# A change to a kernel

A Trainium2 kernel in raw Bass. Each change is traced through the code before it is run; then its result is given, and at the end why.

## The inputs

From the reference program:

~~~python
D_MODEL = 1024
BATCH = 1
SEQ = 512
DEPTH = 2
CHUNK = 64
Q_BLOCK = 128
EPS = 1e-6
D_PLE = 256
D_FF = 2816
A_HEADS = 8
A_KV_HEADS = 2
A_HEAD_DIM = 64
A_WINDOW = 128
A_WINDOW_CHUNKS = A_WINDOW // CHUNK
S5_CH = 256
S5_GROUP = 16
S5_GROUPS = S5_CH // S5_GROUP
S5_STATE = 64
C_HEADS = 8
C_HEAD_DIM = 64
C_Q_RANK = 256
C_KV_RANK = 128
IDX_HEADS = 4
IDX_DIM = 64
TOPK_MAX = 256
D_HEADS = 4
D_HEAD_DIM = 64
EV_WIDTHS = (A_HEADS * A_HEAD_DIM, A_KV_HEADS * A_HEAD_DIM, A_KV_HEADS * A_HEAD_DIM, S5_CH)
EV_IN = A_HEADS * A_HEAD_DIM + 2 * A_KV_HEADS * A_HEAD_DIM + S5_CH
EV_OUT = A_HEADS * A_HEAD_DIM + S5_CH
OD_WIDTHS = (C_Q_RANK, C_KV_RANK, IDX_DIM, IDX_HEADS,
             2 * D_HEADS * D_HEAD_DIM, 2 * D_HEADS * D_HEAD_DIM, 2 * D_HEADS * D_HEAD_DIM)
OD_IN = C_Q_RANK + C_KV_RANK + IDX_DIM + IDX_HEADS + 6 * D_HEADS * D_HEAD_DIM
OD_OUT = C_HEADS * C_HEAD_DIM + 2 * D_HEADS * D_HEAD_DIM
kernel_name = 'hybrid_streaming_encoder'
~~~

The reference program's inputs, by name, type and shape:

~~~text
x: float32 [1, 512, 1024]
p: float32 [2, 1, 512, 256]
norms: float32 [2, 4, 1024]
ffn_w_gate: float32 [2, 2, 1024, 2816]
ffn_w_up: float32 [2, 2, 1024, 2816]
ffn_w_down: float32 [2, 2, 2816, 1024]
ple_w_gate: float32 [2, 1024, 1024]
ple_w_proj: float32 [2, 256, 1024]
ev_w_in: float32 [1, 1024, 1024]
ev_w_out: float32 [1, 768, 1024]
a_sinks: float32 [1, 8]
s5_lam_re: float32 [1, 16, 64]
s5_lam_im: float32 [1, 16, 64]
s5_log_dt: float32 [1, 16]
s5_b_re: float32 [1, 16, 64, 16]
s5_b_im: float32 [1, 16, 64, 16]
s5_c_re: float32 [1, 16, 16, 64]
s5_c_im: float32 [1, 16, 16, 64]
s5_d: float32 [1, 16, 16]
s5_w_glu: float32 [1, 256, 256]
od_w_in: float32 [1, 1024, 1988]
od_w_out: float32 [1, 1024, 1024]
c_q_norm: float32 [1, 256]
c_kv_norm: float32 [1, 128]
c_w_uq: float32 [1, 256, 512]
c_w_uk: float32 [1, 128, 8, 64]
c_w_uv: float32 [1, 128, 8, 64]
c_w_qidx: float32 [1, 256, 256]
d_lam_q1: float32 [1, 64]
d_lam_k1: float32 [1, 64]
d_lam_q2: float32 [1, 64]
d_lam_k2: float32 [1, 64]
d_head_norm: float32 [1, 128]
final_norm: float32 [1024]
~~~

## The kernel

This version passes the check below. Parts that the changes do not touch are left out, as marked.

~~~python
from contextlib import ExitStack
import math
import concourse.bass as bass
from concourse import mybir
F32 = mybir.dt.float32
F32R = mybir.dt.float32r
I32 = mybir.dt.int32
ACT = mybir.ActivationFunctionType
ALU = mybir.AluOpType
AX_X = mybir.AxisListType.X
MULT, ADD, SUB = ALU.mult, ALU.add, ALU.subtract
P = 128
D = 1024
T = 512
FF = 2816
KD = D // P
NF = FF // P
# ... lines 18 to 25 left out
HD = 64
# ... lines 27 to 39 left out
FFN_UP, FFN_DOWN = 2 * NF, NF
PLAINS = (6, 4, 6, 4)
PLAIN_BANKS = ((0, 1), (2, 3), (5, 6), (0, 1), (2, 3), (0, 1))
SQUARED = (2, 6)
FAST_BEFORE = tuple(sum(NF - p for p in PLAINS[:f]) for f in range(4))
# ... lines 45 to 50 left out
STARTS = tuple(sum(LENGTHS[:i]) for i in range(len(LENGTHS) + 1))
# ... lines 52 to 56 left out
CHOOSING = tuple(m for m in range(NQ) if (m + 1) * QB > KEEP)
# ... lines 58 to 60 left out
D_UNITS = 4 * NQ
# ... lines 62 to 70 left out
SELECTS = {4: 1, 6: 1, 7: 5, 8: 5, 9: 4, 10: 4, 11: 4, 12: 3, 13: 4, 14: 1}
# ... lines 72 to 95 left out
def encoder(nc, A, out):
    with ExitStack() as ctx:
# ... lines 98 to 105 left out
        act_hi, at_hi = sb("act_hi", [P, NF * T], F32R)
        act_lo, at_lo = sb("act_lo", [P, NF * T], F32R)
# ... lines 108 to 127 left out
        def over(name, shape, where, dt=F32):
            return nc.alloc_sbuf_tensor_at(name, shape, dt, offset=where)
        free_hi, free_lo = at_hi + 8 * tile_bytes, at_lo + 8 * tile_bytes
# ... lines 131 to 135 left out
        prob = [over(f"prob{i}", [P, HEADS, P], a)
                for i, a in enumerate((free_lo + 24576, at_hi + 8192))]
# ... lines 138 to 142 left out
        sc_re = over("sc_re", [P, S5_J, S5_C], at_hi + 6 * tile_bytes)
        sc_im = over("sc_im", [P, S5_J, S5_C], at_hi + 7 * tile_bytes)
# ... lines 145 to 154 left out
        c_re = over("c_re", [P, S5_J, S5_P, S5_L], at_hi)
        c_im = over("c_im", [P, S5_J, S5_P, S5_L], at_hi + 4096)
        w_re = over("w_re", [P, S5_J, P], at_hi + 8192)
# ... lines 158 to 189 left out
        guess = over("guess", [P, 2, T], at_hi)
        guess_sq = over("guess_sq", [P, 2, T], at_hi + 2 * tile_bytes)
# ... lines 192 to 197 left out
                for m, a in zip(CHOOSING, (free_lo + 18432, free_lo + 16384, free_lo + 14336))]
        lam_vec = over("lam_vec", [P, 4, HD], free_lo + 19456)
        work = over("work", [P, T], free_lo + 20480)
        rank = over("rank", [P, T], free_lo + 22528)
        pt = over("pt", [P, 2, T], free_lo + 24576)
        relu = over("relu", [P, IDX, T], at_lo)
        lam_prod = over("lam_prod", [P, 2, HD], at_lo + 4 * tile_bytes)
        o_d = over("o_d", [P, 4, T], at_hi + 4 * tile_bytes)
        unused = over("unused", [P, 4, T], at_lo + 4 * tile_bytes)
        q_t = over("q_t", [P, 4, T], at_x)
        k_t = over("k_t", [P, 4, T], at_x + 8192)
        v_h = over("v_h", [P, 4, T], at_x_lo)
        sm = [over(f"sm{i}", [P, T], a) for i, a in enumerate(
            (at_t1, at_t1 + 2048, at_t2, at_t2 + 2048, at_square, at_square + 2048))]
# ... lines 212 to 217 stand in the diff
        xs_hi = over("xs_hi", [P, 4, KH, HALF], at_hi + 6 * tile_bytes, F32R)
        xs_lo = over("xs_lo", [P, 4, KH, HALF], at_hi + 14 * tile_bytes, F32R)
        corner_hi = over("corner_hi", [P, KH, HALF], at_hi + 2 * tile_bytes, F32R)
        corner_lo = over("corner_lo", [P, KH, HALF], at_hi + 4 * tile_bytes, F32R)
        part_sum = over("part_sum", [P, 4, T], at_x)
        p_raw = over("p_raw", [P, PLE_K, T], at_hi)
        p_hi = over("p_hi", [P, PLE_K, T], at_hi + 2 * tile_bytes, F32R)
        p_lo = over("p_lo", [P, PLE_K, T], at_hi + 4 * tile_bytes, F32R)
        result = over("result", [P, KD, T], free_lo)
        first_sq = over("first_sq", [P, KD, T], free_lo)
        ps = ctx.enter_context(nc.psum_tensor("ps", [P, 8, T], F32))
        scratch_u = nc.dram_tensor("scratch_u", [S5_G * S5_P, S5_L, S5_C], F32).ap()
        scratch_y = nc.dram_tensor("scratch_y", [S5_G * S5_P, S5_L, S5_C], F32).ap()
        raw_loaded = [sem(f"raw_loaded{i}") for i in range(SLOTS)]
# ... lines 232 to 248 left out
        corrected = sem("corrected")
        corrections = [0]
        tile_done = sem("tile_done")
        z_ready = sem("z_ready")
        p_loaded = sem("p_loaded")
        p_hi_ready = sem("p_hi_ready")
        p_ready = sem("p_ready")
        ple_scaled = sem("ple_scaled")
        ple_gate = sem("ple_gate")
        ple_term = sem("ple_term")
        x_free = sem("x_free")
        stored = sem("stored")
        out_ready = sem("out_ready")
        end = {n: sem(f"end_{n}") for n in ("square", "sums", "std", "rstd", "diag", "spread",
                                            "copied", "gained", "out")}
# ... lines 264 to 269 stand in the diff
        tab_act = sem("tab_act")
        tab_pe = sem("tab_pe")
        tab_taps = sem("tab_taps")
        tab_zero = sem("tab_zero")
        tab_c = sem("tab_c")
        tab_moved = sem("tab_moved")
        tab_in = sem("tab_in")
        glu_loaded = sem("glu_loaded")
        pads_ready = sem("pads_ready")
        u_moved = sem("u_moved")
        u_sorted = sem("u_sorted")
        y_moved = sem("y_moved")
        s5 = {n: sem(f"s5_{n}") for n in ("x_done", "step", "state_ready", "y_done", "y_copied",
                                          "skip_done", "gelu_done", "glu_done", "gate_ready",
                                          "prod_done", "hi_ready", "lo_ready")}
# ... lines 285 to 297 left out
        def turn_of(first, j, i=0):
            return i + (first + j) // SLOTS
        def split_hi(act, first, j, i=0):
# ... lines 301 to 307 left out
        def split_lo(dve, first, j, i=0):
            if isinstance(i, int) and first + 4 * i + j >= CHUNKS:
                return
            slot = slot_of(first, j)
            dve.wait_ge(hi_ready, i * 4 + (first + j + 1))
            dve.tensor_tensor(w_lo[:, slot], raw[:, slot], w_hi[:, slot].bitcast(F32), SUB)\
               .then_inc(split_ready, 1)
        def counted(each, f, i, b, n):
            return i * (2 * each) + (each * (b - PLAINS[f] + FAST_BEFORE[f]) + n)
        def halves_of(first, b):
            turn = 2 * (first % SLOTS)
            t2 = (turn + 4) % (2 * SLOTS)
            t4 = t2 + 1 + b % 2
            return {"own": slice(turn, turn + 2), "B11": turn, "B21": turn + 1,
                    "T13": slice((turn + 2), (turn + 4)), "T1": turn + 2, "T3": turn + 3,
                    "T24": slice(t2, t4 + 1, t4 - t2), "T2": t2, "T4": t4,
# ... lines 324 to 329 stand in the diff
        def z_base(n):
            return 0 if n == 1 else EV_IN
        def tiles_before(n, k):
            return KD * (n - 1) + k + 1
        AFTER = 8
        POOL_OUT = 2
        def sums_before(n):
            return sum(KD - 1 if m == 0 else 2 * KD - 1 - GROUP * (m in SQUARED) for m in range(n))
        def squares_before(n):
            return KD + GROUP * SQUARED.index(n)
        def gained_lo(dve, n, k):
            dve.wait_ge(x_hi_ready, KD * n + k + 1)
            if n == 0:
                dve.wait_ge(h_loaded[k // 2], 16)
            dve.scalar_tensor_tensor(out=x_lo[:, k], in0=h[:, k], scalar=gains[:, n, k:k + 1],
                                     in1=x_hi[:, k].bitcast(F32), op0=MULT, op1=SUB)\
               .then_inc(x_lo_ready, 1)
        def corrected_root(dve, i, dst, mean):
# ... lines 348 to 352 left out
            return dve.scalar_tensor_tensor(out=dst[:], in0=guess_sq[:, i], scalar=1.5,
# ... lines 354 to 358 left out
        def act_low(dve, f, t):
            dve.wait_ge(ffn_sems["act_hi_ready"], t + 1 + NF * f)
# ... lines 361 to 363 left out
        def tiles_split(j):
            return range(2 if j == 0 else 4 + 2 * j, min(6 + 2 * j, NF))
        def ffn_up_dve(dve, f, n, first):
            s = ffn_sems
            plain = PLAINS[f]
            pair = plain // 2
            def gate(t):
# ... lines 371 to 373 left out
            def up(t):
                dve.wait_ge(chunk_used, first + 2 * t + 2)
                dve.tensor_tensor(t2[:, t % 2], ps[:, PLAIN_BANKS[t][1]], rstd[:], MULT)\
                   .then_inc(s["up_scaled"], 1)
            def plain_product(t):
                dve.wait_ge(s["up_scaled"], t + 1 + NF * f)
                dve.wait_ge(s["silu_done"], t + 1 + NF * f)
                dve.tensor_tensor(act_f[:, t * T:(t + 1) * T], t2[:, t % 2], t1[:, t % 2], MULT)\
                   .then_inc(s["prod_done"], 1)
            def normalised(pair):
                rows = slice(2 * pair, 2 * pair + 2)
                dve.wait_ge(fast["x_gained"], KD * f + 2 * pair + 2)
                dve.tensor_tensor(xn[:, rows], xn[:, rows],
                                  rstd[:].unsqueeze(1).to_broadcast([P, 2, T]), MULT)\
                   .then_inc(fast["x_normed"], 1)
            def weight_sums(i, b):
                slot = slot_of(first, 2 * b)
# ... lines 391 to 408 stand in the diff
                   .then_inc(fast["t_ready"], 1)
            def own_lo(i, b, which):
                slot = slot_of(first, 2 * b)
                at = halves_of(first, b)[("own", "B22")[which]]
                src = raw_half[:, 2 * slot:2 * slot + 2] if which == 0 else raw_half[:, 2 * slot + 3]
                dve.wait_ge(hi_ready, i * 4 + (first + 2 * b + which + 1))
                dve.tensor_tensor(wf_lo[:, at], src, wf_hi[:, at].bitcast(F32), SUB)\
                   .then_inc(split_ready, 1)
            def gate_left(i, b):
                dve.wait_ge(fast["product"], counted(5, f, i, b, 4))
                dve.wait_ge(fast["copied"], counted(4, f, i, b, 1))
                dve.tensor_tensor(t1[:, b % 2, 0:HALF], ps[:, banks_of(b)[1], 0:HALF],
                                  part_sum[:, 0, HALF:], ADD).then_inc(s["gate_scaled"], 1)
            def up_right(i, b):
                dve.wait_ge(fast["copied"], counted(4, f, i, b, 4))
# ... lines 424 to 429 left out
            def product(i, b):
                dve.wait_ge(s["up_scaled"], i * 2 + (b + 1) + NF * f)
                dve.wait_ge(s["silu_done"], i * 2 + (b + 1) + NF * f)
                dve.scalar_tensor_tensor(out=act_f[:, bass.ds((i * 2 + b) * T, T)],
# ... lines 434 to 452 left out
            def residual_lo(o):
                dve.wait_ge(fast["x_hi"], 7 * f + o + 1)
                if o < 4:
                    dst, src, hi = xs_lo[:, o], x_sum[:, o], xs_hi[:, o]
                elif o == 4:
                    dst, src, hi = corner_lo[:], quarter(xn, o), corner_hi[:]
                else:
                    dst, src, hi = (quarter(a, o) for a in (x_lo, xn, x_hi))
                dve.tensor_tensor(dst, src, hi.bitcast(F32), SUB).then_inc(fast["x_ready"], 1)
            def opening_tile():
                weight_sums(pair, 1)
                gate_left(pair, 0)
                own_lo(pair, 1, 0)
                sums_lo(pair, 1, 1)
                up_right(pair, 0)
                sums_lo(pair, 1, 0)
                own_lo(pair, 1, 1)
# ... lines 470 to 475 stand in the diff
                own_lo(i, b + 1, 0)
                up_right(i, b)
                sums_lo(i, b + 1, 1)
                own_lo(i, b + 1, 1)
                up_left(i, b)
                product(i, b)
            def last_tile(i, b):
                act_low(dve, f, 0)
                act_low(dve, f, 1)
                gate_left(i, b)
                split_lo(dve, first, FFN_UP)
                up_right(i, b)
                split_lo(dve, first, FFN_UP + 1)
                up_left(i, b)
                product(i, b)
            def passage_of_six():
# ... lines 492 to 498 left out
                gate(0)
                up(0)
# ... lines 501 to 509 left out
                gate(1)
                up(1)
# ... lines 512 to 515 left out
                gate(2)
                up(2)
# ... lines 518 to 525 left out
                gate(3)
                up(3)
# ... lines 528 to 532 left out
                gate(4)
                up(4)
                sums_lo(3, 0, 1)
                plain_product(4)
                gate(5)
                sums_lo(3, 0, 0)
                up(5)
# ... lines 540 to 543 left out
            def passage_of_four():
# ... lines 545 to 547 left out
                gate(0)
                up(0)
# ... lines 550 to 557 left out
                gate(1)
                up(1)
# ... lines 560 to 569 left out
                gate(2)
                up(2)
                sums_lo(2, 0, 1)
                plain_product(2)
                gate(3)
                sums_lo(2, 0, 0)
                up(3)
# ... lines 577 to 580 left out
            if plain == 6:
# ... lines 582 to 585 left out
            fast_tile(pair, 1)
            with dve.Fori(pair + 1, NF // 2 - 1, 1) as i:
                fast_tile(i, 0)
                fast_tile(i, 1)
            fast_tile(NF // 2 - 1, 0)
            last_tile(NF // 2 - 1, 1)
        def down_dve(dve, n, first, steps, q, scale, after=None, early={}, beside=(), split=0, f=None):
# ... lines 593 to 627 left out
        def ple_dve(dve, layer, n, first, last=False):
# ... lines 629 to 671 left out
        def scale_tile(dve, n, first, j, bank, dsts):
            dve.wait_ge(chunk_used, first + j + 1)
            for dst, rows in dsts:
                last = dve.tensor_tensor(dst, ps[rows, bank], rstd[rows], MULT)
# ... lines 676 to 706 left out
        def biggest(dve, i):
# ... lines 708 to 716 left out
            less, sink = (sc[:, r, i::4].unsqueeze(2).to_broadcast([P, 2, NQ])
# ... lines 718 to 794 left out
        def s5_exp(do, dve, dst, src, n):
            k, r, a = row(K_, n), row(RES, n), row(ACC, n)
            do(dve.tensor_scalar(k, src, 1.0 / math.log(2.0), ROUND, MULT, ADD))
            do(dve.tensor_scalar(k, k, ROUND, None, SUB))
            do(dve.tensor_scalar(k, k, -126.0, 127.0, ALU.max, ALU.min))
            do(dve.scalar_tensor_tensor(out=r, in0=k, scalar=-LN2[0], in1=src, op0=MULT, op1=ADD))
# ... lines 801 to 807 left out
            do(dve.tensor_tensor(dst, a, whole.bitcast(F32), MULT))
# ... lines 809 to 851 left out
        def s5_powers_dve(dve):
# ... lines 853 to 857 left out
            while n < S5_L:
                dve_cmul(dve, pw_re[:, n + 1:2 * n + 1], pw_im[:, n + 1:2 * n + 1],
                         pw_re[:, 1:n + 1], pw_im[:, 1:n + 1],
                         pw_re[:, n:n + 1].to_broadcast([P, n, S5_J]),
                         pw_im[:, n:n + 1].to_broadcast([P, n, S5_J]), [P, n, S5_J])
                n *= 2
            TAB["powers"] = count[0]
        def powers(rising):
            return [pw[:, slice(1, S5_L + 1) if rising else slice(S5_L - 1, None, -1)]
                    .rearrange("p s j -> p j s").unsqueeze(2)
                    .to_broadcast([P, S5_J, S5_P, S5_L]) for pw in (pw_re, pw_im)]
        def each_step(small):
            return small[:].unsqueeze(3).to_broadcast([P, S5_J, S5_P, S5_L])
        def s5_inputs_dve(dve):
            dve.wait_ge(tab_in, 64)
            z = [sc[:, r].unsqueeze(2).to_broadcast(FULL) for r in (ZR, ZI)]
# ... lines 874 to 887 left out
        def s5_rotor_dve(dve, n):
# ... lines 889 to 891 left out
            dve_cmul(dve, e_re[:, :, n:2 * n], e_im[:, :, n:2 * n], e_re[:, :, 0:n],
                     e_im[:, :, 0:n], sc[:, UR].unsqueeze(2).to_broadcast(size),
                     sc[:, UI].unsqueeze(2).to_broadcast(size), size)
# ... lines 895 to 898 left out
        def s5_decay_dve(dve):
            tab_do(dve, dve.tensor_copy(decay[:], sc[:, MAG8].unsqueeze(2)
                                        .to_broadcast([P, S5_J, S5_C])))
            tab_do(dve, dve.memset(decay[:, :, 0], 0.0))
        def s5_outputs_dve(dve, part):
            def do(o, a, b, op):
                tab_do(dve, dve.tensor_tensor(o, a, b, op))
            if part == 0:
                less = minus[:, 0:1].unsqueeze(2).to_broadcast(FULL)
# ... lines 908 to 953 left out
        def od_dve(dve):
# ... lines 955 to 1013 left out
            def select(count):
                for number in range(chosen[1], min(chosen[1] + count, STEPS * len(CHOOSING))):
# ... lines 1016 to 1020 left out
                    src = rest if at else scores
# ... lines 1022 to 1033 left out
                    do(dve.max(out=top, in_=src))
                    if at < ROUNDS - 1:
                        do(dve.match_replace(out=rest, in_to_replace=top, in_values=src,
# ... lines 1037 to 1041 left out
            def mask(u):
# ... lines 1043 to 1047 left out
                added = kept[CHOOSING.index(m)][:] if kind == "c" and m in CHOOSING \
# ... lines 1049 to 1051 left out
                for s in (2 * u, 2 * u + 1):
# ... lines 1053 to 1055 left out
                    dve.tensor_tensor_reduce(
                        out=sm[s % len(sm)][:, 0:keys], in0=ps[:, 2 + s % 2, 0:keys], in1=added,
# ... lines 1058 to 1086 left out
            def d_squares():
                dve.wait_ge(od_s["d_raw"], 5 * 4)
                sums = job[:, 2, 0:2 * D_UNITS:2]
                dve.tensor_tensor(stat[:, 5], sums, sums, MULT).then_inc(od_s["d_step"], 1)
# ... lines 1091 to 1121 left out
            for j in range(OD_IN):
# ... lines 1123 to 1140 left out
                for k, at in groups_of_chunk(j + 1).items():
                    ahead = min(left, at * SELECTS.get(j, 0) // 8)
                    select(ahead)
                    mask(k)
                    mix(k - 1)
                    left -= ahead
# ... lines 1147 to 1186 left out
        def _(dve):
# ... lines 1188 to 1200 left out
            down_dve(dve, 1, STARTS[0] + FFN_UP, NF // 2, 0, 0.5,
# ... lines 1202 to 1206 left out
            down_dve(dve, 3, STARTS[3] + FFN_UP, NF // 2, 2, 0.5, lambda v: embedding_lo(v, 0), f=1)
            ple_dve(dve, 0, 3, STARTS[4])
            ffn_up_dve(dve, 2, 4, STARTS[5])
            down_dve(dve, 5, STARTS[5] + FFN_UP, NF // 2, 3, 0.5, f=2)
            od_dve(dve)
            ffn_up_dve(dve, 3, 6, STARTS[8])
            down_dve(dve, 7, STARTS[8] + FFN_UP, NF // 2, 5, 0.5, lambda v: embedding_lo(v, 1), f=3)
# ... lines 1214 to 1218 left out
            dve.tensor_tensor(t1[:, 0].rearrange("p (m q) -> p m q", m=NQ),
                              ident[:].unsqueeze(1).to_broadcast(blocks),
                              stat[:, 5, 0:NQ].unsqueeze(2).to_broadcast(blocks), MULT)\
# ... lines 1222 to 1227 left out
        def _(sp):
            sp.dma_start(gains[:], A["gains"]).then_inc(gains_loaded, 16)
            for slot in range(SLOTS):
                sp.dma_start(raw[:, slot], A["weights"][slot]).then_inc(raw_loaded[slot], 16)
                if slot == 0:
                    sp.wait_ge(h_loaded[1], 16)
            sp.dma_start(s5_par[:], A["s5_par"]).then_inc(s5_loaded, 16)
            sp.dma_start(params[:], A["params"]).then_inc(param_loaded, 16)
            sp.dma_start(sc[:, SINKS], A["sinks"]).then_inc(param_loaded, 16)
            def load(place):
                sp.wait_ge(split_ready, place - SLOTS + 1)
                sp.dma_start(raw[:, place % SLOTS], A["weights"][chunk_at(place)])\
                  .then_inc(raw_loaded[place % SLOTS], 16)
            def load_turns(begin, end):
                with sp.Fori(begin, end, 1) as i:
                    for slot in range(SLOTS):
                        sp.wait_ge(split_ready, i * SLOTS + (slot - SLOTS + 1))
                        sp.dma_start(raw[:, slot], A["weights"][bass.ds(i * SLOTS + slot, 1)]
# ... lines 1246 to 1290 left out
        def sum_squares(pool, n, between=None):
            done = sums_before(n)
            for k in range(KD - 1 if n == NORMS - 1 else KD):
                if between and k == GROUP:
                    between(pool)
                pool.wait_ge(h_ready, tiles_before(n, k))
                if k == 0:
                    pool.wait_ge(ssq_ready, n)
                    pool.tensor_tensor(sumsq[:], h[:, 0], h[:, 0], MULT).then_inc(sum_step, 1)
                    done += 1
                    continue
                if n in SQUARED and k >= GROUP:
                    pool.wait_ge(squared, squares_before(n) + k - GROUP + 1)
                else:
                    pool.tensor_tensor(square[:, k % 2], h[:, k], h[:, k], MULT)\
                        .then_inc(sum_step, 1)
                    done += 1
                    pool.wait_ge(sum_step, done)
# ... lines 1309 to 1314 stand in the diff
                              (c0_im, "s5_c_im")):
                pool.dma_start(dst[:], A[name]).then_inc(tab_in, 16)
        def placed_zero(pool):
            pool.wait_ge(chunk_used, STARTS[0] + FFN_UP + NF // 2 + 6)
            pool.memset(placed[:], 0.0).then_inc(tab_zero, 1)
        def ev_pool(pool):
            pool.memset(k_pad[:, 0:CH], 0.0).then_inc(pads_ready, 1)
            pool.memset(v_pad[:, 0:CH], 0.0).then_inc(pads_ready, 1)
            pool.memset(s_re[:, :, 0:1], 0.0).then_inc(pads_ready, 1)
            pool.memset(s_im[:, :, 0:1], 0.0).then_inc(pads_ready, 1)
            for m in range(NQ):
                if m == 2:
                    pool.wait_ge(chunk_used, STARTS[2])
                    pool.dma_start(w_glu[:], A["w_glu"]).then_inc(glu_loaded, 16)
                pool.wait_ge(ev["recip"], m + 1)
                pool.tensor_tensor(prob[m % 2][:], prob[m % 2][:],
                                   stat[:, 4 + m % 2, 0:HEADS].unsqueeze(2)
                                   .to_broadcast([P, HEADS, P]), MULT).then_inc(ev["normed"], 1)
        def load_embedding(pool, layer, segment):
            pool.wait_ge(chunk_used, STARTS[segment + 1] - NF // 2 + 3)
            pool.dma_start(p_raw[:], A["pT"][layer].rearrange("(k p) t -> p k t", p=P))\
                .then_inc(p_loaded, 16)
        def od_pool(pool):
            pool.wait_ge(chunk_used, STARTS[6])
            for dst, name in ((w_qidx, "w_qidx"), (w_uq, "w_uq"), (w_uk, "w_uk"), (w_uv, "w_uv"),
                              (lam_vec, "lam_vec")):
                pool.dma_start(dst[:], A[name]).then_inc(od_s["w_loaded"], 16)
# ... lines 1342 to 1360 left out
            def d_scale(i):
                pool.wait_ge(od_s["d_rstd"], 1)
                blocks = o_d[:, i].rearrange("p (m d) -> p m d", m=NQ)
                pool.tensor_tensor(blocks, blocks, stat[:, 5, NQ * i:NQ * i + NQ].unsqueeze(2)
                                   .to_broadcast([P, NQ, P]), MULT).then_inc(od_s["d_scaled"], 1)
            for u in range(D_UNITS, UNITS):
                pool.wait_ge(od_s["c_recip"], u - D_UNITS + 1)
                for s in (2 * u, 2 * u + 1):
                    buf = sm[s % len(sm)][:, 0:keys_of(u)]
                    pool.tensor_tensor(buf, buf, job[:, 3, s:s + 1].to_broadcast([P, keys_of(u)]),
                                       MULT).then_inc(od_s["c_normed"], 1)
                if 0 <= u - D_UNITS - 5 < 4:
                    d_scale(u - D_UNITS - 5)
        @block.gpsimd
        def _(pool):
            pool.memset(eps[:], EPS).then_inc(const_ready, 1)
            pool.memset(ones[:], 1.0).then_inc(const_ready, 1)
            pool.memset(minus[:], -1.0).then_inc(const_ready, 1)
            pool.memset(ident[:], 0.0).then_inc(const_ready, 1)
            pool.wait_ge(const_ready, 4)
# ... lines 1381 to 1397 stand in the diff
            for k in range(POOL_OUT):
                pool.tensor_scalar(result[:, k], h[:, k], gains[:, 8, k:k + 1], None, MULT)\
                    .then_inc(end["gained"], 1)
            pool.wait_ge(end["copied"], 1)
            pool.wait_ge(end["gained"], POOL_OUT)
            for k in range(POOL_OUT):
                pool.tensor_tensor(result[:, k], result[:, k], rstd[:], MULT)\
                    .then_inc(end["out"], 1)
        def root(act, n):
            act.wait_ge(ssq_ready, n + 1)
            act.activation(std[:], ps[:, 3 if n in (3, 7) else 4], ACT.Sqrt, bias=eps[:, 0:1],
                           scale=1.0 / D).then_inc(std_ready, 1)
        def latent_guesses(act):
            latent = ((std, 1.0 / (2 * P)), (sumsq, 1.0 / P))
# ... lines 1412 to 1427 left out
        def act_high(act, f, t, first=None):
            span = slice(t * T, (t + 1) * T)
            act.wait_ge(ffn_sems["prod_done"], t + 1 + NF * f)
# ... lines 1431 to 1433 left out
               .then_inc(ffn_sems["act_hi_ready"], 1)
        def tile_squared(act, n, k):
            act.wait_ge(sum_step, sums_before(n) + min(2 * k - 3, k + 2))
            act.activation(square[:, k % 2], h[:, k], ACT.Square).then_inc(squared, 1)
        def ffn_up_act(act, f, n, first, split=True):
            s = ffn_sems
            plain = PLAINS[f]
            pair = plain // 2
            def silu(tile):
                act.wait_ge(s["gate_scaled"], tile + 1 + NF * f)
                act.activation(t1[:, tile % 2], t1[:, tile % 2], ACT.Silu).then_inc(s["silu_done"], 1)
            def gained(ks):
                if n == 0:
                    act.wait_ge(sum_step, KD - 1)
# ... lines 1448 to 1453 stand in the diff
                src = raw_half[:, 2 * slot:2 * slot + 2] if which == 0 else raw_half[:, 2 * slot + 3]
                act.wait_ge(raw_loaded[slot + which], turn_of(first, 2 * b + which, i) * 16 + 16)
                if isinstance(i, int) and 2 * i + b == plain:
                    act.wait_ge(chunk_used, first + 2 * plain - (3, 0)[which])
                elif which == 0:
                    act.wait_ge(fast["product"], counted(5, f, i, b - 1, 4))
                else:
                    act.wait_ge(chunk_used, i * 4 + (first + 2 * b - 1))
# ... lines 1462 to 1473 stand in the diff
                act.wait_ge(fast["product"], counted(5, f, i, b, (1, 2, 3, 5)[which]))
                act.wait_ge(s["up_scaled" if which else "gate_scaled"], i * 2 + b + NF * f)
                act.activation(part_sum[:, which, HALF:], ps[:, bank, 0:HALF],
                               ACT.Copy).then_inc(fast["copied"], 1)
            def silu_left(i, b):
                act.wait_ge(s["gate_scaled"], i * 2 + (b + 1) + NF * f)
                act.activation(t1[:, b % 2, 0:HALF], t1[:, b % 2, 0:HALF], ACT.Silu)
            def silu_right(i, b):
                act.wait_ge(chunk_used, i * 4 + (first + 2 * b + 2))
                act.wait_ge(s["prod_done"], i * 2 + (b - 1) + NF * f)
                act.activation(t1[:, b % 2, HALF:], ps[:, banks_of(b)[0], 0:HALF], ACT.Silu)\
                   .then_inc(s["silu_done"], 1)
            def residual_hi(o):
                if o < 4:
                    act.wait_ge(fast["x_sums"], 4 * f + (1, 3, 3, 4)[o])
                    dst, src = xs_hi[:, o], x_sum[:, o]
                else:
                    if o == 4:
                        act.wait_ge(fast["x_normed"], 4 * f + 4)
                        dst = corner_hi[:]
                    else:
                        act.wait_ge(chunk_used, first + 2 * plain)
                        dst = quarter(x_hi, o)
# ... lines 1497 to 1502 stand in the diff
                own_hi(pair, 1, 0)
                copy_part(pair, 0, 3)
                sums_hi(pair, 1, 1)
# ... lines 1506 to 1513 stand in the diff
                sums_hi(i, b + 1, 0)
                own_hi(i, b + 1, 0)
                copy_part(i, b, 3)
# ... lines 1517 to 1522 stand in the diff
                act_high(act, f, 1)
                copy_part(i, b, 0)
                copy_part(i, b, 1)
                copy_part(i, b, 2)
                act.wait_ge(fast["product"], counted(5, f, i, b, 4))
                split_hi(act, first, FFN_UP)
                copy_part(i, b, 3)
                split_hi(act, first, FFN_UP + 1)
                silu_left(i, b)
                silu_right(i, b)
            def passage_of_six():
                if split:
                    split_hi(act, first, 2)
                    split_hi(act, first, 3)
                if n == 4:
                    root(act, n)
                    gained(range(KH))
                    split_hi(act, first, 4)
                    gained(range(KH, KD))
                elif n:
                    root(act, n)
                    split_hi(act, first, 4)
                    gained(range(KD))
                else:
                    split_hi(act, first, 4)
# ... lines 1548 to 1553 stand in the diff
                split_hi(act, first, 6)
                silu(1)
                split_hi(act, first, 7)
                for o in range(4):
                    residual_hi(o)
                silu(2)
                split_hi(act, first, 8)
                split_hi(act, first, 9)
                residual_hi(4)
                silu(3)
                split_hi(act, first, 10)
                split_hi(act, first, 11)
                own_hi(3, 0, 0)
                silu(4)
                sums_hi(3, 0, 1)
                silu(5)
                sums_hi(3, 0, 0)
                residual_hi(5)
                own_hi(3, 0, 1)
                residual_hi(6)
            def passage_of_four():
                split_hi(act, first, 2)
                split_hi(act, first, 3)
                if n == 4:
                    gained(range(2))
                root(act, n)
# ... lines 1580 to 1585 stand in the diff
                    residual_hi(o)
                silu(1)
                split_hi(act, first, 6)
                residual_hi(4)
                split_hi(act, first, 7)
                own_hi(2, 0, 0)
                silu(2)
                sums_hi(2, 0, 1)
                silu(3)
                sums_hi(2, 0, 0)
                residual_hi(5)
                own_hi(2, 0, 1)
                residual_hi(6)
            if plain == 6:
                passage_of_six()
            else:
# ... lines 1602 to 1611 stand in the diff
                split_hi(act, first, AHEAD + j)
                if f is not None:
                    for t in tiles_split(j):
                        act_high(act, f, t, first)
                if j in early:
                    early[j](act)
            for j in range(steps):
                split_hi(act, first, AHEAD + steps + j)
                if j < GROUP and n < NORMS - 1:
                    gained_hi(act, n, j)
                if after and j == at:
                    after(act)
            if then:
                then(act)
            if n < NORMS - 1:
# ... lines 1627 to 1633 left out
        def ple_act(act, layer, n, first, last=False):
# ... lines 1635 to 1658 left out
        def s5_turned_act(act):
            for half in range(4):
                act.wait_ge(tab_pe, half + 1)
                dst = (w_re, w_im)[half // 2]
                act.activation(dst[:, 4 * (half % 2):4 * (half % 2) + 4],
# ... lines 1664 to 1711 left out
        def ev_act(act):
# ... lines 1713 to 1725 left out
            def gate(t):
# ... lines 1727 to 1730 left out
            gate(0)
            out_hi(act, 3)
            gate(1)
# ... lines 1734 to 1737 left out
        def od_act(act):
# ... lines 1739 to 1760 left out
            def turned(u):
# ... lines 1762 to 1774 left out
                pair = slice(2 * (u % 2), 2 * (u % 2) + 2)
                act.activation(pt_c[:, pair, 0:keys], ps[:, 5:7, 0:keys], ACT.Copy)\
# ... lines 1777 to 1867 left out
        def _(act):
            x_rows = A["xT"].rearrange("(k p) t -> p k t", p=P)
# ... lines 1870 to 1888 left out
            down_act(act, 1, STARTS[0] + FFN_UP, NF // 2, early={1: angles},
# ... lines 1890 to 1894 left out
            down_act(act, 3, STARTS[3] + FFN_UP, NF // 2, lambda a: embedding_hi(a, 0), f=1)
            ple_act(act, 0, 3, STARTS[4])
            ffn_up_act(act, 2, 4, STARTS[5])
            down_act(act, 5, STARTS[5] + FFN_UP, NF // 2, f=2)
            od_act(act)
            ffn_up_act(act, 3, 6, STARTS[8])
            down_act(act, 7, STARTS[8] + FFN_UP, NF // 2, lambda a: embedding_hi(a, 1), f=3)
# ... lines 1902 to 1908 left out
            act.wait_ge(end["sums"], 1)
# ... lines 1910 to 1913 left out
        def in_chunk(pe, first, j, bank, i=0, n=None, rhs=(x_hi, x_lo), between=None, freed=None,
                     rows=range(KD)):
# ... lines 1916 to 1936 left out
        def down_chunk(pe, first, j, group, start, stop_, rhs_hi, rhs_lo, i=0, whole=True,
                       inside={}):
# ... lines 1939 to 1958 left out
        def ffn_up_pe(pe, f, n, first):
# ... lines 1960 to 1966 left out
            plain = PLAINS[f]
            for j in range(2 if n == 4 else 0, 2 * plain):
                t, half = divmod(j, 2)
                before = [e for e in range(t) if PLAIN_BANKS[e] == PLAIN_BANKS[t]]
                if before:
                    pe.wait_ge(s[("gate_scaled", "up_scaled")[half]], before[-1] + 1 + NF * f)
# ... lines 1973 to 1984 left out
            def fast_tile(i, b):
                first_bank, left_bank, right_bank = banks_of(b)
                at = halves_of(first, b)
                def mixed(o):
                    return xs_hi[:, o], xs_lo[:, o]
                def unmixed(o):
                    if o == 4:
                        return corner_hi, corner_lo
                    return quarter(x_hi, o), quarter(x_lo, o)
                pe.wait_ge(split_ready, i * 4 + (first + 2 * b + 1))
                pe.wait_ge(fast["x_ready"], 7 * f + 5)
                pe.wait_ge(s["silu_done"], i * 2 + (b - 1) + NF * f)
                product(first_bank, at["B11"], *unmixed(4), True, False, fast["product"])
                turned = isinstance(i, int) and 2 * i + b < plain + 2
                pe.wait_ge(fast["t_ready"], counted(2, f, i, b, 1 if turned else 2))
                pe.wait_ge(s["up_scaled"], i * 2 + (b - 1) + NF * f)
                product(right_bank, at["T1"], *mixed(0), True, False, fast["product"])
                if turned:
                    pe.wait_ge(fast["t_ready"], counted(2, f, i, b, 2))
                pe.wait_ge(fast["copied"], counted(4, f, i, b, 1))
                product(first_bank, at["T2"], *mixed(1), False, False, fast["product"])
                pe.wait_ge(fast["x_ready"], 7 * f + 6)
                pe.wait_ge(s["gate_scaled"], i * 2 + (b - 1) + NF * f)
                product(left_bank, at["B21"], *unmixed(5), True, True, fast["product"])
                pe.wait_ge(fast["copied"], counted(4, f, i, b, 3))
                product(first_bank, at["T3"], *mixed(2), False, False, fast["product"])
                pe.wait_ge(split_ready, i * 4 + (first + 2 * b + 2))
                product(right_bank, at["B22"], *mixed(3), False, True, chunk_used)
                pe.wait_ge(fast["x_ready"], 7 * f + 7)
                pe.wait_ge(fast["copied"], counted(4, f, i, b, 4))
                product(first_bank, at["T4"], *unmixed(6), False, True, chunk_used)
            fast_tile(plain // 2, 0)
            fast_tile(plain // 2, 1)
            with pe.Fori(plain // 2 + 1, NF // 2, 1) as i:
                fast_tile(i, 0)
                fast_tile(i, 1)
        def down_pe(pe, first, steps, ready, between={}, tiles=None, inside={}):
            for group in range(2):
                begin = first + steps * group
                def rhs(a, m):
                    return lambda row: a[:, bass.ds((m * 2 + row) * T, T)]
# ... lines 2026 to 2038 left out
                if steps > 8:
                    with pe.Fori(0, 2, 1) as i:
# ... lines 2041 to 2052 left out
        def ffn_pe(pe, f, n, first, between={}):
            ffn_up_pe(pe, f, n, first)
            pe.wait_ge(std_ready, n + 1)
            def ready(pe, m):
                pe.wait_ge(ffn_sems["act_ready"], m * 2 + 2 + NF * f)
            down_pe(pe, first + FFN_UP, NF // 2, ready, between)
# ... lines 2059 to 2105 left out
        def s5_taps_pe(pe):
            pe.wait_ge(tab, TAB["outputs"])
            pe.wait_ge(tab_act, 5)
            for j in range(S5_J):
                for whole in (False, True):
                    for part, (b, c0, c) in enumerate(((bb_re, c0_re, c_re), (bb_im, c0_im, c_im))):
                        for half in range(2):
                            rows = slice(S5_N * half, S5_N * half + S5_N)
                            dst = ps[0:S5_P, 4 + 2 * half + j // 4, (j % 4) * P:(j % 4 + 1) * P]
                            cols, x = (dst[:, 0:S5_P], c0[rows, j])
                            if whole:
                                cols, x = (dst[:, S5_P:], c[rows, j, :, 0:S5_L - 1]
# ... lines 2118 to 2146 left out
        def scores(pe, i):
# ... lines 2148 to 2151 left out
            for m in range(NQ):
                for kv in range(2):
                    rows = slice(HD * kv, HD * kv + HD)
                    for half in range(2):
                        n = 2 * m + half
                        dst = ps[HD * half:HD * half + HD, ev_bank(i) + kv, m * P:(m + 1) * P]
                        last = pe.matmul(dst, zq[rows, i, n * CH:(n + 1) * CH],
# ... lines 2159 to 2434 left out
        def _(pe):
# ... lines 2436 to 2471 left out
            last.then_inc(end["sums"], 1)
# ... lines 2473 to 2489 left out
def layout(np, x):
    g = {k: np.asarray(v) for k, v in x.items()}
    def ffn(i, j):
        gate, up = (_out_tiles(np, g[n][i, j]) for n in ("ffn_w_gate", "ffn_w_up"))
        both = np.stack([gate, up], 1).reshape(-1, P, BLOCKS, P)
        return [both, _row_pairs(np, g["ffn_w_down"][i, j])]
    def ple(i):
        gate = _out_tiles(np, g["ple_w_gate"][i])
        proj = _row_pairs(np, g["ple_w_proj"][i])
        return [np.stack([(gate if w[0] == "G" else proj)[int(w[1])] for w in PLE_ORDER])]
# ... lines 2500 to 2509 left out
    weights = np.concatenate(chunks, 0)
# ... lines 2511 to 2522 left out
    arrays = {
        "xT": g["x"][0].T, "pT": g["p"][:, 0].transpose(0, 2, 1), "weights": weights,
# ... lines 2525 to 2538 left out
def kernel(**inputs):
# ... lines 2540 to 2544 left out
    A = {k: nc.dram_tensor("in_" + k, v.shape, mybir.dt.from_np(v.dtype), kind="ExternalInput").ap()
         for k, v in arrays.items()}
    out = nc.dram_tensor("out", (D, T), F32, kind="ExternalOutput").ap()
    encoder(nc, A, out)
    r = run_bass_kernel_spmd(nc, [{"in_" + k: v for k, v in arrays.items()}], core_ids=[0])
    return np.ascontiguousarray(r.results[0]["out"].T).reshape(1, T, D)
~~~

## The check

Each version is built for the chip and then run in the instruction-level simulator with its race detector on. The run must end, and the outputs must be finite and agree with the reference within bounds. A version can fail by a data race, a semaphore race, a deadlock, NaN or inf, wrong values, a read of memory that it has not written, or a refusal by the build. The simulator fills memory that was never written with NaN and refuses most reads of bytes that still belong to an earlier tile.

## Change 1, to the kernel above

~~~diff
--- before.py
+++ after.py
@@ -212,6 +212,7 @@
         raw_half, wf_hi, wf_lo = (a[:].rearrange("p s (h b) f -> p (s h) (b f)", h=2)
                                   for a in (raw, w_hi, w_lo))
         w_sum = over("w_sum", [P, 4, T], at_square)
+        other_sums = over("other_sums", [P, 2, T], at_hi)
         act_f = over("act_f", [P, NF * T], at_lo)
         xn = over("xn", [P, KD, T], at_lo + 6 * tile_bytes)
         x_sum = over("x_sum", [P, 4, KH, HALF], at_lo + 14 * tile_bytes)
@@ -264,6 +265,7 @@
         ffn_sems = {n: sem(f"ffn_{n}") for n in (
             "gate_scaled", "silu_done", "up_scaled", "prod_done", "act_hi_ready", "act_ready")}
         fast = {n: sem(f"fast_{n}") for n in (
+            "even_loaded", "odd_loaded", "even_added", "odd_added",
             "x_gained", "x_normed", "x_sums", "x_hi", "x_ready", "w_sums", "t_hi",
             "t_ready", "product", "copied")}
         tab = sem("tab")
@@ -324,6 +326,14 @@
                     "B22": (turn + 7) % (2 * SLOTS)}
         def banks_of(b):
             return ((5, 6, 7), (0, 1, 2))[b % 2]
+        def loaded(b):
+            return fast[("even_loaded", "odd_loaded")[b % 2]]
+        def added(b):
+            return fast[("even_added", "odd_added")[b % 2]]
+        def turns_of(f, i, b):
+            return i * 32 + (b // 2 + 1 + (FAST_BEFORE[f] - PLAINS[f]) // 2) * 32
+        def loaded_sums(b):
+            return other_sums[:] if b % 2 else w_sum[:, 0:2]
         def quarter(a, o):
             rows = slice(0, KH) if o == 4 else slice(KH, KD)
             return a[:, rows, slice(HALF, T) if o == 6 else slice(0, HALF)]
@@ -391,18 +401,15 @@
                 own = raw_half[:, 2 * slot:2 * slot + 4]
                 for k in range(2):
                     dve.wait_ge(raw_loaded[slot + k], turn_of(first, 2 * b + k, i) * 16 + 16)
-                dve.tensor_tensor(w_sum[:, 0:2], own[:, 0:4:3],
-                                  own[:, 2].unsqueeze(1).to_broadcast([P, 2, T]), ADD)\
+                dve.wait_ge(added(b), turns_of(f, i, b))
+                dve.tensor_tensor(w_sum[:, 2], loaded_sums(b)[:, 0], own[:, 3], ADD)\
                    .then_inc(fast["w_sums"], 1)
-                dve.wait_ge(fast["w_sums"], counted(3, f, i, b, 1))
-                dve.tensor_tensor(w_sum[:, 2], w_sum[:, 0], own[:, 3], ADD)\
-                   .then_inc(fast["w_sums"], 1)
-                dve.wait_ge(fast["w_sums"], counted(3, f, i, b, 2))
+                dve.wait_ge(fast["w_sums"], counted(2, f, i, b, 1))
                 dve.tensor_tensor(w_sum[:, 3], w_sum[:, 2], own[:, 1], ADD)\
                    .then_inc(fast["w_sums"], 1)
             def sums_lo(i, b, which):
                 at = halves_of(first, b)[("T24", "T13")[which]]
-                src = w_sum[:, 2:4] if which == 0 else w_sum[:, 0:2]
+                src = w_sum[:, 2:4] if which == 0 else loaded_sums(b)
                 turned = isinstance(i, int) and 2 * i + b < plain + 2
                 dve.wait_ge(fast["t_hi"], counted(2, f, i, b, 2 - which if turned else 1 + which))
                 dve.tensor_tensor(wf_lo[:, at], src, wf_hi[:, at].bitcast(F32), SUB)\
@@ -470,6 +477,7 @@
                 up_left(pair, 0)
                 product(pair, 0)
             def fast_tile(i, b):
+                dve.wait_ge(fast["t_ready"], counted(2, f, i, b, 2))
                 weight_sums(i, b + 1)
                 sums_lo(i, b + 1, 0)
                 gate_left(i, b)
@@ -1309,6 +1317,21 @@
                 pool.tensor_tensor(sumsq[:], sumsq[:], square[:, k % 2], ADD).then_inc(sum_step, 1)
                 done += 1
                 pool.wait_ge(sum_step, done)
+        def block_sums(pool, f, first):
+            plain = PLAINS[f]
+            pair = plain // 2
+            def sums(i, b):
+                dst = loaded_sums(b)
+                up = A["weights"][bass.ds(i * 4 + (first + 2 * b + 1), 1)]\
+                    .rearrange("a p b f -> (a p) (b f)")
+                pool.wait_ge(loaded(b), turns_of(f, i, b))
+                pool.dma_start(dst[:, 0], up[:, 0:T], accum_op=ADD).then_inc(added(b), 16)
+                pool.dma_start(dst[:, 1], up[:, 0:T], accum_op=ADD).then_inc(added(b), 16)
+            sums(pair, 0)
+            sums(pair, 1)
+            with pool.Fori(pair + 1, NF // 2, 1) as i:
+                sums(i, 0)
+                sums(i, 1)
         def s5_loads(pool):
             pool.wait_ge(chunk_used, STARTS[0] + FFN_UP)
             for dst, name in ((b_re, "s5_b_re"), (b_im, "s5_b_im"), (c0_re, "s5_c_re"),
@@ -1381,17 +1404,21 @@
             pool.affine_select(out=ident[:], in_=ident[:], compare_op=ALU.not_equal, fill=1.0,
                                base=0, pattern=[[-1, P]], channel_multiplier=1)\
                 .then_inc(const_ready, 1)
+            block_sums(pool, 0, STARTS[0])
             s5_loads(pool)
             sum_squares(pool, 1, placed_zero)
             pool.wait_ge(chunk_used, STARTS[1])
             ev_pool(pool)
             sum_squares(pool, 2)
+            block_sums(pool, 1, STARTS[3])
             load_embedding(pool, 0, 3)
             sum_squares(pool, 3)
             sum_squares(pool, 4)
+            block_sums(pool, 2, STARTS[5])
             sum_squares(pool, 5)
             od_pool(pool)
             sum_squares(pool, 6)
+            block_sums(pool, 3, STARTS[8])
             load_embedding(pool, 1, 8)
             sum_squares(pool, 7)
             sum_squares(pool, 8)
@@ -1448,6 +1475,16 @@
                 for k in ks:
                     act.activation(xn[:, k], h[:, k], ACT.Copy, scale=gains[:, n, k:k + 1])\
                        .then_inc(fast["x_gained"], 1)
+            def load_blocks(i, b):
+                gate, up = (A["weights"][bass.ds(i * 4 + (first + 2 * b + k), 1)]
+                            .rearrange("a p b f -> (a p) (b f)") for k in range(2))
+                dst = loaded_sums(b)
+                act.dma_start(dst[:, 0], gate[:, 0:T]).then_inc(loaded(b), 16)
+                act.dma_start(dst[:, 1], up[:, T:]).then_inc(loaded(b), 16)
+            def load_ahead(i, b):
+                act.wait_ge(fast["t_ready"], counted(2, f, i, b - 2, 2))
+                act.wait_ge(fast["w_sums"], counted(2, f, i, b - 2, 1))
+                load_blocks(i, b)
             def own_hi(i, b, which):
                 slot = slot_of(first, 2 * b)
                 at = halves_of(first, b)[("own", "B22")[which]]
@@ -1462,12 +1499,15 @@
                 act.activation(wf_hi[:, at], src, ACT.Copy).then_inc(hi_ready, 1)
             def sums_hi(i, b, which):
                 at = halves_of(first, b)[("T24", "T13")[which]]
-                src = w_sum[:, 2:4] if which == 0 else w_sum[:, 0:2]
+                src = w_sum[:, 2:4] if which == 0 else loaded_sums(b)
                 if isinstance(i, int) and 2 * i + b == plain:
                     act.wait_ge(chunk_used, first + 2 * plain - (1, 2)[which])
                 else:
                     act.wait_ge(fast["product"], counted(5, f, i, b - 1, (3, 5)[which]))
-                act.wait_ge(fast["w_sums"], counted(3, f, i, b, (3, 1)[which]))
+                if which == 0:
+                    act.wait_ge(fast["w_sums"], counted(2, f, i, b, 2))
+                else:
+                    act.wait_ge(added(b), turns_of(f, i, b))
                 act.activation(wf_hi[:, at], src, ACT.Copy).then_inc(fast["t_hi"], 1)
             def copy_part(i, b, which):
                 bank = banks_of(b)[(0, 2, 0, 0)[which]]
@@ -1497,6 +1537,7 @@
                     src = quarter(xn, o)
                 act.activation(dst, src, ACT.Copy).then_inc(fast["x_hi"], 1)
             def opening_tile():
+                load_ahead(pair, 2)
                 copy_part(pair, 0, 0)
                 copy_part(pair, 0, 1)
                 copy_part(pair, 0, 2)
@@ -1506,8 +1547,9 @@
                 silu_left(pair, 0)
                 sums_hi(pair, 1, 0)
                 own_hi(pair, 1, 1)
+                load_ahead(pair, 3)
                 silu_right(pair, 0)
-            def fast_tile(i, b):
+            def fast_tile(i, b, ahead=True):
                 copy_part(i, b, 0)
                 copy_part(i, b, 1)
                 copy_part(i, b, 2)
@@ -1517,6 +1559,8 @@
                 sums_hi(i, b + 1, 1)
                 silu_left(i, b)
                 own_hi(i, b + 1, 1)
+                if ahead:
+                    load_ahead(i, b + 3)
                 silu_right(i, b)
             def last_tile(i, b):
                 act_high(act, f, 0)
@@ -1548,6 +1592,8 @@
                     split_hi(act, first, 5)
                     root(act, n)
                     gained(range(KD))
+                load_blocks(pair, 0)
+                load_blocks(pair, 1)
                 silu(0)
                 if n:
                     split_hi(act, first, 5)
@@ -1580,6 +1626,8 @@
                 gained(range(2 if n == 4 else 0, KH))
                 split_hi(act, first, 4)
                 gained(range(KH, KD))
+                load_blocks(pair, 0)
+                load_blocks(pair, 1)
                 silu(0)
                 split_hi(act, first, 5)
                 for o in range(4):
@@ -1602,10 +1650,12 @@
                 passage_of_four()
             opening_tile()
             fast_tile(pair, 1)
-            with act.Fori(pair + 1, NF // 2 - 1, 1) as i:
+            with act.Fori(pair + 1, NF // 2 - 2, 1) as i:
                 fast_tile(i, 0)
                 fast_tile(i, 1)
-            fast_tile(NF // 2 - 1, 0)
+            fast_tile(NF // 2 - 2, 0)
+            fast_tile(NF // 2 - 2, 1, ahead=False)
+            fast_tile(NF // 2 - 1, 0, ahead=False)
             last_tile(NF // 2 - 1, 1)
         def down_act(act, n, first, steps, after=None, at=AFTER, split=0, early={}, then=None, f=None):
             for j in range(split, steps):
~~~

### Trace

1. The diff in order.
- `other_sums` [P, 2, T] F32 is placed at `at_hi`: 4096 bytes, the first two tiles of `act_hi`.
- Four semaphores are added: `even_loaded`, `odd_loaded`, `even_added`, `odd_added`.
- The helpers `loaded`, `added`, `turns_of` and `loaded_sums` are added. Even b uses `w_sum[:, 0:2]`, odd b uses `other_sums`.
- DVE `weight_sums` loses its first sum. `w_sums` counts 2 per tile instead of 3.
- DVE `sums_lo` reads `loaded_sums(b)` when which == 1. `fast_tile` gains a `t_ready` wait.
- Pool gains `block_sums`: two accumulating DMAs per tile, called once per f.
- ACT gains `load_blocks` and `load_ahead`. `sums_hi` with which == 1 waits on `added(b)`.
- ACT's `Fori` ends one trip earlier. Two tiles are peeled with `ahead=False`.

2. Are the sums the same? `own` views four half chunks: gate 0, gate 1, up 0, up 1. The removed line made own 0 + own 2 and own 3 + own 2. Now `gate[:, 0:T]` and `up[:, T:]` are loaded, and `up[:, 0:T]` is added to both. The values match, F32 throughout. The accumulation is issued from Pool, which the Trainium skill's DMA page requires for accumulate. `chunk_at` is left out, but `load_turns` indexes `A["weights"]` by `i * SLOTS + slot`, the same place numbering.

3. Do the counts fit? For f=0, plain 6, pair 3, FAST_BEFORE 0: `turns_of(0, 3, 0)` = 96 + (1 - 3)*32 = 32. Tile (10, 1) gives 320 - 64 = 256, and odd tiles 7, 9, ..., 21 number eight, so 8*32 = 256. For f=1, FAST_BEFORE 16, plain 4, pair 2: 64 + (1 + 6)*32 = 288 = 256 + 32. `w_sums` for the first tile of f=0: 3*0... `counted(2, 0, 3, 0, 1)` = 12 + 2*(0 - 6) + 1 = 1. These agree.

4. Is each tile loaded exactly once? For f=0 the passage loads (3,0) and (3,1). The opening loads (3,2) = (4,0) and (3,3) = (4,1). `fast_tile(3, 1)` loads (3,4) = (5,0). Trips i = 4 to 8 load (i+1, 1) and (i+2, 0), ending at (9,1) and (10,0). `fast_tile(9, 0)` loads (9,3) = (10,1). The two peeled tiles load nothing. Every tile is covered.

5. Can a shared semaphore be met early? The two loads of a tile add 32 on `loaded(b)`, and Pool waits for the full multiple of 32. The next load of that parity follows `act.wait_ge(fast["t_ready"], counted(2, f, i, b - 2, 2))`, and both `t_ready` increments descend from a full `added` wait. Two turns of one parity are never in flight together.

6. Is the buffer free when refilled? `load_ahead` waits for both `sums_lo` of the tile two before, and for the first `w_sums`. ACT's own `sums_hi` reads come before the DVE through `t_hi`. All readers of the pair are therefore finished.

7. Could the new waits deadlock? ACT in `fast_tile(i, b)` waits for `t_ready` of b+1 before `silu_right(i, b)`. DVE reaches `sums_lo(i, b + 1, 1)` after `gate_left` and `up_right`, whose `copied` increments ACT has already given, and before `product`, which needs `silu_done`. The Pool sequence runs `block_sums` after the sum of squares for each norm, which `root` needs first. No cycle shows in the printed lines.

8. `w_sum[:, 0:2]` also overlies `square`. The loads in the passage follow `root(act, n)`, which waits `ssq_ready`, so the squares have been consumed. That overlap is ordered.

9. `other_sums` overlies `act_hi` tiles 0 and 1. Who writes those within the same FFN? ACT's `last_tile` begins with `act_high(act, f, 0)` and `act_high(act, f, 1)`, whose span is `slice(t * T, (t + 1) * T)`: exactly `other_sums[:, 0]` and `[:, 1]`. The last fast tile, (10, 1), is odd, so its sums lie there. Are its readers done?

10. The readers for (10, 1) are as follows.
- The accumulating DMAs finish before `sums_hi` through `added`.
- DVE `weight_sums(10, 1)` reads `[:, 0]`. ACT sees that through the `w_sums` wait in `sums_hi(10, 1, 0)`.
- ACT `sums_hi(10, 1, 1)` reads both halves and precedes in ACT's own queue; no wait of ACT before `act_high` covers it.
- DVE `sums_lo(10, 1, 1)` reads both halves after `t_hi`, and signals `t_ready`.

11. What does ACT wait for between that `t_hi` and `act_high(act, f, 0)`?
- `silu_left(10, 0)` waits `gate_scaled`, from `gate_left(10, 0)`, which DVE issues before `sums_lo(10, 1, 1)`.
- `own_hi(10, 1, 1)` waits `chunk_used` of first + 41, from PE's "B22" product of tile (10, 0).
- `silu_right(10, 0)` waits `chunk_used` of first + 42 and `prod_done` of tile (9, 1). The first is PE's "T4" product of (10, 0), which needs `copied` 4 and `x_ready`.
- `act_high` waits `prod_done` >= 1 + NF * f, met long before.

12. Does PE carry the ordering? PE waits for (10, 1)'s `t_ready` only in its own `fast_tile` for (10, 1), after the "T4" product of (10, 0). ACT first depends on products of (10, 1) in `copy_part(i, b, 0)`, after both `act_high` calls. In other tiles `load_ahead(i, b + 3)` would wait on `t_ready` of b+1, but `fast_tile(NF // 2 - 1, 0, ahead=False)` skips it.

13. Lines 1431 to 1433 of `act_high` are left out. Its `first=None` argument is passed only from `down_act`; `last_tile` omits it, so a wait that needs `first` would not apply here. No printed line orders DVE's read of `other_sums` before ACT's write of `act_hi`. The Trainium skill's architecture page states that engines run independently and synchronise only through semaphores.

14. If DVE is late, `sums_lo` would subtract from overwritten bytes. The race detector needs only the missing order. It arises first at the end of f=0 and again for each f. Forecast: the version fails by a data race between ACT's `act_high` write and DVE's `sums_lo(10, 1, 1)` read at `at_hi`. The remaining doubt is the hidden lines of `act_high`.

Verdict before the run: it fails with a data race (chance of passing: 12 in 100).

### Result

The version failed with a data race.

~~~text
RaceCondition: Single-core race (core 0)
WRITE(act_hi) without proper synchronization with prior op READ(other_sums_144) which is DVE instruction #214, but this WRITE is only synchronized with DVE instructions through #211.
Prior Instruction I-513 : DVE TensorTensor wait:S[fast_t_hi]>=32 out=[dt.float32r@w_lo_set+1024:[[4096, 128], [1, 1024]]] in=[dt.float32@other_sums_144_set:[[1024, 128], [1, 1024]], dt.float32@w_hi_set+1024:[[4096, 128], [1, 1024]]] op=AluOpType.subtract  update:S[fast_t_ready]++1
Current Instruction I-4729 : ACT Activation wait:S[ffn_prod_done]>=1 out=[dt.float32r@act_hi_set:[[11264, 128], [1, 512]]] in=[dt.float32@act_f_145_set:[[11264, 128], [1, 512]], 0, 1, 0] func=ActivationFunctionType.Copy  update:S[ffn_act_hi_ready]++1
~~~

## Trying a fix

Steps 9 to 13 found it: DVE #214 is `sums_lo(10, 1, 1)` of f=0 (`fast_t_hi` >= 32); I-4729 is `act_high(act, f, 0)`. ACT's order reaches only #211. `last_tile` must supply the `t_ready` wait, 40 - 10 + 2 = 32, for both tiles.

~~~diff
--- before.py
+++ after.py
@@ -1564,4 +1564,5 @@
                 silu_right(i, b)
             def last_tile(i, b):
+                act.wait_ge(fast["t_ready"], counted(2, f, i, b, 2))
                 act_high(act, f, 0)
                 act_high(act, f, 1)
~~~

The second `t_ready` increment of (10, 1) comes from the reported read itself, so both `act_high` writes follow it. No cycle arises: DVE needs `gate_scaled`-independent inputs, `copied` 4 and `t_hi` 32, all issued by ACT before `last_tile`. For f=1 the count is 40 + 2 * 13 + 2 = 68, continuing the series. The doubt is a race in a later passage, where `other_sums` meets other overlays of `at_hi`; the norm's chain should order those. Chance of passing: 83 in 100.

The patched version passed the check.

The run confirms that waiting for the last `t_ready` removes the reported race, and that no deadlock or further fault shows; the patched version was not run on a chip. It cures the fault, giving up the overlap of ACT's two `act_high` copies with DVE's last `sums_lo`. The forecast's "all issued by ACT" is incomplete: `gate_left` also waits for PE's `fast["product"]`, and `weight_sums` for Pool's `added(b)`. Nor are those inputs independent of `gate_scaled`: `copy_part(10, 0, 0)` waits for the count that tile (9, 1) gives, which closes no cycle.

## Why change 1 failed

In the passing kernel these sums lay in `w_sum` at `at_square`, apart from `act_hi`, so `act_high` needed no order after their last reader. The deciding rule is in the Trainium skill's architecture page: engines run in parallel, and unsynchronised access to the same memory is a real hazard. A late DVE read on a chip would subtract from overwritten bytes (not run).

The trace in hindsight. The trace's forecast was right. Steps 9 to 12 decided it.

Three details are false. Step 7: "runs `block_sums` after the sum of squares for each norm"; `block_sums(pool, 0, STARTS[0])` directly follows the `affine_select`, with no `sum_squares` for norm 0 between. Step 11: "`prod_done` of tile (9, 1)"; `i * 2 + (b - 1)` gives 19, tile index 18, which is (9, 0). Step 12: "In other tiles `load_ahead(i, b + 3)` would wait"; tile (9, 1) also has `ahead=False`.

Step 13's doubt about left-out lines of `act_high` is settled: whatever they hold, they did not order the write after the read. Step 7 leaned partly on left-out lines of `up_right`; the patched version ran to the end, which supports its finding of no cycle.

To carry over. When a change overlays a new buffer on memory that a later phase writes, check that every access to the buffer is ordered before that write. Look in particular at the last trips of a loop, where a wait that guards the next refill may be left out.
